# A change to a kernel

A Trainium2 kernel in raw Bass. Each change is traced through the code before it is run; then its result is given, and at the end why.

## The inputs

From the reference program:

~~~python
D_MODEL = 2048
BATCH = 1
SEQ = 256
DEPTH = 2
PLE_DIM = 256
D_A = D_MODEL // 2
A_GROUPS = 8
CONV_A_WIDTH = 31
D_B = D_MODEL // 2
RG_HEADS = 8
RG_HEAD_DIM = D_B // RG_HEADS
CONV_B_WIDTH = 4
RG_C = 8.0
SB_HEADS = 16
SB_HEAD_DIM = D_MODEL // SB_HEADS
BLOCK_Q = 128
D_FF = 4 * D_MODEL
N_EVEN = (DEPTH + 1) // 2
N_ODD = DEPTH // 2
EPS = 1e-6
D_IN_REC = 2 * D_A + 2 * D_B
kernel_name = "hybrid_conformer_rglru_stickbreaking_trunk"
_drawn_inputs = setup_inputs
def setup_inputs(seed: int = 0) -> dict:
    key = jax.random.key(seed)
    ks = jax.random.split(key, 32)
    f32 = jnp.float32
    nrm = lambda k, shape, fan_in: jax.random.normal(k, shape, f32) * (fan_in ** -0.5)
    gain = lambda k, shape: 1.0 + 0.05 * jax.random.normal(k, shape, f32)
    small = lambda k, shape: 0.02 * jax.random.normal(k, shape, f32)
    a_c = jax.random.uniform(ks[16], (N_EVEN, D_B), f32, 0.9, 0.999)
    a0 = a_c ** (1.0 / RG_C)
    rg_lambda = jnp.log(a0) - jnp.log1p(-a0)
    return {
        "x": jax.random.normal(ks[0], (BATCH, SEQ, D_MODEL), f32),
        "p": jax.random.normal(ks[1], (DEPTH, BATCH, SEQ, PLE_DIM), f32),
        "norm_mix_g": gain(ks[2], (DEPTH, D_MODEL)),
        "norm_mlp_g": gain(ks[3], (DEPTH, D_MODEL)),
        "norm_ple_g": gain(ks[4], (DEPTH, D_MODEL)),
        "norm_f_g": gain(ks[5], (D_MODEL,)),
        "w_in_rec": nrm(ks[6], (N_EVEN, D_MODEL, D_IN_REC), D_MODEL),
        "conv_a_w": nrm(ks[7], (N_EVEN, CONV_A_WIDTH, D_A), CONV_A_WIDTH),
        "conv_a_b": small(ks[8], (N_EVEN, D_A)),
        "ln_a_g": gain(ks[9], (N_EVEN, D_A)),
        "ln_a_b": small(ks[10], (N_EVEN, D_A)),
        "conv_b_w": nrm(ks[11], (N_EVEN, CONV_B_WIDTH, D_B), CONV_B_WIDTH),
        "conv_b_b": small(ks[12], (N_EVEN, D_B)),
        "w_rg_a": nrm(ks[13], (N_EVEN, RG_HEADS, RG_HEAD_DIM, RG_HEAD_DIM), RG_HEAD_DIM),
        "b_rg_a": small(ks[14], (N_EVEN, D_B)),
        "w_rg_x": nrm(ks[15], (N_EVEN, RG_HEADS, RG_HEAD_DIM, RG_HEAD_DIM), RG_HEAD_DIM),
        "b_rg_x": small(ks[17], (N_EVEN, D_B)),
        "rg_lambda": rg_lambda,
        "w_out_rec": nrm(ks[18], (N_EVEN, D_A + D_B, D_MODEL), D_A + D_B),
        "w_qkv": nrm(ks[19], (N_ODD, D_MODEL, 3 * D_MODEL), D_MODEL),
        "w_o_attn": nrm(ks[20], (N_ODD, D_MODEL, D_MODEL), D_MODEL),
        "w_mlp_up": nrm(ks[21], (DEPTH, D_MODEL, D_FF), D_MODEL),
        "w_mlp_down": nrm(ks[22], (DEPTH, D_FF, D_MODEL), D_FF),
        "w_ple_proj": nrm(ks[23], (DEPTH, PLE_DIM, D_MODEL), PLE_DIM),
        "w_ple_gate": nrm(ks[24], (DEPTH, D_MODEL, D_MODEL), D_MODEL),
    }
def setup_inputs(seed=0):
    import zlib
    import numpy as np
    out = dict(_drawn_inputs(seed))
    spreads = {}
    factors = {'norm_ple_g': 7.326, 'conv_a_b': 3.157, 'ln_a_b': 6.832, 'b_rg_a': 52.824, 'b_rg_x': 29.04}
    for name, (base, spread) in spreads.items():
        noise = np.random.default_rng([zlib.crc32(name.encode()), seed]).standard_normal(out[name].shape)
        drawn = base * np.exp(spread * noise) if base else spread * noise
        out[name] = __import__('jax').numpy.asarray(drawn.astype(out[name].dtype))
    for name, factor in factors.items():
        out[name] = (out[name] * factor).astype(out[name].dtype)
    return out
~~~

## The kernel

This version passes the check below. Parts that the changes do not touch are left out, as marked.

~~~python
from contextlib import ExitStack
import concourse.bass as bass
from concourse import mybir
P = 128
D = 2048
T = 256
FF = 4 * D
PLE = 256
DA = D // 2
DB = D // 2
CA = 31
CB = 4
DH = 128
NT = D // P
NG = D // T
CHUNK = 1024
NRAW = 4
NSPL = 8
EPS = 1e-6
PAD_A = CA - 1
PAD_B = CB - 1
XRP = PAD_B + T + 1
ALU = mybir.AluOpType
ACT = mybir.ActivationFunctionType
F32 = mybir.dt.float32
F32R = mybir.dt.float32r
AX_X = mybir.AxisListType.X
G_REC, C_REC = 0, 2
C_RG = 8
G_GLU, C_GLU = 8, 34
# ... lines 31 to 34 left out
G_GATE0, C_GATE0 = 104, 359
G_QKV, C_QKV = 112, 391
G_PLE1, C_PLE1 = 136, 487
G_OUT1, C_OUT1 = 144, 492
G_MLP1, C_MLP1 = 152, 524
G_GATE1, C_GATE1 = 216, 780
# ... lines 41 to 49 stand in the diff
LN_G = CONV_A_B + 8
LN_B = LN_G + 8
CONV_B_W = LN_B + 8
CONV_B_B = CONV_B_W + 8 * CB
RG_BA = CONV_B_B + 8
RG_BX = RG_BA + 8
LAMBDA = RG_BX + 8
NPAR = LAMBDA + 8
def trunk(nc, xT, pT, par, w_in, w_rg_a, w_rg_x, w_out, w_qkv, w_o, w_up, w_down, w_proj, w_gate, outT):
    with ExitStack() as ctx:
        def sb(name, shape, dt=F32):
            return ctx.enter_context(nc.sbuf_tensor(name, shape, dt))
        def sem(name):
            return ctx.enter_context(nc.semaphore(name))
# ... lines 64 to 66 left out
        cross = sb("cross", [P, 2, T])
        tv = sb("tv", [P, 2, T])
        nacc = sb("nacc", [P, T])
        rB = sb("rB", [P, T])
# ... lines 71 to 81 left out
        XA = sb("XA", [P, NT, 2, T], F32R)
        with nc.sbuf_tensor("glu", [P, 8, PAD_A + T], F32) as glu, \
                nc.sbuf_tensor("xrp", [P, 2, XRP], F32) as xrp, \
                nc.sbuf_tensor("rest", [P, 8 * 2 * T - 8 * (PAD_A + T) - 2 * XRP], F32), \
                nc.sbuf_tensor("rg", [P, 8, 2, T], F32) as rg:
            pass
        XB = sb("XB", [P, NT, 2, T], F32R)
        with nc.sbuf_tensor("qk0", [P, 2, 2, 2, T], F32R) as qk0, nc.sbuf_tensor("v0", [P, 2, 2, T], F32R) as v0, \
                nc.sbuf_tensor("te", [P, 2, 384], F32) as te:
            pass
        pp = sb("pp", [P, NT, T])
        with nc.sbuf_tensor("wrg", [P, 2, 4, 2, 256], F32R) as wrg:
            pass
        with nc.sbuf_tensor("mlt", [P, 8, T], F32) as mlt, nc.sbuf_tensor("dec", [P, 8, T], F32) as dec:
            pass
        with nc.sbuf_tensor("y", [P, 8, T], F32) as y, nc.sbuf_tensor("y2", [P, T], F32) as y2, \
                nc.sbuf_tensor("dg", [P, NDG, P], F32) as dg, nc.sbuf_tensor("ident", [P, P], F32) as ident:
# ... lines 99 to 104 left out
        ps = ctx.enter_context(nc.psum_tensor("ps", [P, 4, 512], F32))
        Z = ctx.enter_context(nc.psum_tensor("Z", [P, 2, 512], F32))
        O = ctx.enter_context(nc.psum_tensor("O", [P, 2, 512], F32))
# ... lines 108 to 115 left out
        sum_ready = sem("sum_ready")
# ... lines 117 to 138 left out
        dg_used = sem("dg_used")
        conv_taken = sem("conv_taken")
        xr_step = sem("xr_step")
        xr_hi = sem("xr_hi")
        xr_tiles = sem("xr_tiles")
        gr_scaled = sem("gr_scaled")
        gr_ready = sem("gr_ready")
        rg_done = sem("rg_done")
        rg_cross = sem("rg_cross")
        rg_sum = sem("rg_sum")
        rg_act = sem("rg_act")
        rg_vec = sem("rg_vec")
        ln_part = sem("ln_part")
        ln_stat = sem("ln_stat")
        ln_act = sem("ln_act")
        ln_vec = sem("ln_vec")
        qk_scaled = sem("qk_scaled")
        qk_hi = sem("qk_hi")
# ... lines 157 to 175 left out
        out_ready = sem("out_ready")
        stored = sem("stored")
# ... lines 178 to 185 left out
        def bcast(ap, n):
            return ap.unsqueeze(1).broadcast_to([P, n, ap.shape[-1]])
        def par_col(c):
            return params[:, bass.ds(c, 1)]
# ... lines 190 to 193 left out
        def _(sp):
            def load(m, it, src):
                if counts(m - NRAW + 1, it):
                    sp.wait_ge(lo_ready, it * 8 + (m - NRAW + 1))
                sp.dma_start(raw[:, m % NRAW, :, :], src).then_inc(raw_landed[m % NRAW], 16)
# ... lines 199 to 246 left out
            sp.dma_start(params[:, :], par).then_inc(par_landed, 16)
# ... lines 248 to 254 left out
            for j, w in enumerate((w_rg_a, w_rg_x)):
                m = C_RG + j
                sp.wait_ge(lo_ready, m - NRAW + 1)
                dst = raw[:, m % NRAW, :, :].rearrange("p a (b n) -> p (a b) n", b=2)
                sp.dma_start(dst, w[0].rearrange("h i j -> i h j")).then_inc(raw_landed[m % NRAW], 16)
# ... lines 260 to 270 left out
            def load_qkv(s, part, i):
                load_group(C_QKV + 12 * s + 4 * part, i * 3, w_qkv[0], i * 512 + (part * D + 256 * s))
            load_pair(C_QKV, w_qkv[0], (0, D))
            load_qkv(0, 2, 0)
            for part in range(3):
                load_qkv(1, part, 0)
            with sp.Fori(1, 4) as i:
                for s in range(2):
                    for part in range(3):
                        load_qkv(s, part, i)
            load_ple(C_PLE1, 1)
# ... lines 282 to 292 stand in the diff
            pool.memset(onesA[:, :], 1.0 / DA)
            pool.memset(epsb[:, :], EPS)
            pool.memset(y2[:, 0:P], 1.0)
            pool.memset(glu[:, :, 0:PAD_A], 0.0)
            pool.memset(xrp[:, :, 0:PAD_B], 0.0)
# ... lines 298 to 307 left out
        def _(pe):
            def chunk(b, m, it, x, kt0, first, last, tokens_out=False, releases=1):
                pe.wait_ge(lo_ready, it * 8 + (m + 1))
                w = spl[:, m % NSPL, :, :, :]
                for q in range(4):
                    kt, start, stop = kt0 + q, first and q == 0, last and q == 3
                    for o in range(2):
                        c = slice(o * P, (o + 1) * P)
                        if tokens_out:
                            pe.matmul(ps[:, b + o, :], x[:, kt, 0, c], w[:, q, :, :], start=start, stop=False)
                            mm = pe.matmul(ps[:, b + o, 0:256], x[:, kt, 1, c], w[:, q, 0, :], start=False, stop=stop)
                        else:
                            pe.matmul(ps[:, b + o, :], w[:, q, 0, c], x[:, kt, :, :], start=start, stop=False)
                            mm = pe.matmul(ps[:, b + o, 0:256], w[:, q, 1, c], x[:, kt, 0, :], start=False, stop=stop)
                mm.then_inc(chunk_used, releases)
            def gemm(g, gi, m, it, x, tiles=None, rows=(0, 4, 8, 12), tokens_out=False, mid=None):
                if counts(g - 1, gi):
                    pe.wait_ge(sum_ready, gi + (g - 1))
                for j, row in enumerate(rows):
                    if mid is not None and j == len(rows) // 2:
                        mid()
                    if tiles is not None:
                        pe.wait_ge(*tiles[j])
                    chunk(2 * (g % 2), m + j, it, x, row, j == 0, j == len(rows) - 1, tokens_out)
            def first_pair(g, m, x, tiles, stat=None, releases=1, mid=None):
                for j in range(4):
# ... lines 334 to 336 left out
                    for s in range(2):
                        if j == 0 and g + s > 1:
                            pe.wait_ge(sum_ready, g + s - 1)
# ... lines 340 to 343 left out
            def stats(n, columns=False):
# ... lines 345 to 347 left out
                mm = pe.matmul(Z[:, 0, 0:256], onesD[:, :], nacc[:, :], start=True, stop=True)
                if columns:
                    for t in range(2):
                        mm = pe.matmul(Z[:, 0, 256 + t:257 + t], nacc[:, t * P:(t + 1) * P], onesD[:, 0:1],
                                       start=False, stop=True, skip_group_check=True)
                mm.then_inc(stat_ready, 1)
            def after_res(f):
                return [(res_tiles, f + 2 * j + 2) for j in range(4)]
            def ple(g, m, layer, units):
                for u in units:
                    c, b = m + 1 + u // 2, 2 * (u % 2)
                    pe.wait_ge(sum_ready, g + u - 1)
                    pe.wait_ge(lo_ready, c + 1)
                    for k in range(2):
                        x = spl[:, m % NSPL, 2 * layer + k, :, :]
                        for o in range(2):
                            w = spl[:, c % NSPL, 2 * k + u % 2, :, o * P:(o + 1) * P]
                            pe.matmul(ps[:, b + o, :], w[:, 0, :], x, start=(k == 0), stop=False)
                            mm = pe.matmul(ps[:, b + o, 0:256], w[:, 1, :], x[:, 0, :], start=False, stop=(k == 1))
                    if u < 7:
                        mm.then_inc(ple_done, 1)
                    else:
                        mm.then_inc(chunk_used, 5)
            def scores(pr, i, s):
# ... lines 372 to 375 left out
                for e in range(2):
                    for kt, cols, qs in ((0, slice(0, 256), slice(0, 256)), (1, slice(256, 384), slice(P, 256))):
                        kc = slice(kt * P, (kt + 1) * P)
                        for n, (kh, qh) in enumerate(((0, 0), (0, 1), (1, 0))):
                            mm = pe.matmul(Z[:, e, cols], k[:, e, kh, kc], q[:, e, qh, qs],
                                           start=(n == 0 and kt == 0), stop=False, skip_group_check=True)
                mm.then_inc(z_ready, 1)
            def suffix_sums(pr, i):
                pe.wait_ge(soft_split, i * 2 + (pr + 1))
                for e in range(2):
                    for hl in range(2):
                        pe.matmul(Z[:, e, 0:384], ngtri[:, :], ws[:, e, hl, 0:384],
                                  start=False, stop=False, skip_group_check=True)
                        mm = pe.matmul(Z[:, e, P:256], ngone[:, :], ws[:, e, hl, 256:384],
                                       start=False, stop=(hl == 1), skip_group_check=True)
                mm.then_inc(logw_ready, 1)
            def values(pr, i, s):
# ... lines 393 to 397 left out
                for e in range(2):
                    hc = slice(e * P, (e + 1) * P)
                    for kt, cols, wc in ((0, slice(0, 256), slice(0, 256)), (1, slice(P, 256), slice(256, 384))):
                        for n, (vh, wh) in enumerate(((0, 0), (0, 1), (1, 0))):
                            mm = pe.matmul(O[:, e, cols], v[:, kt, vh, hc], ws[:, e, wh, wc],
                                           start=(n == 0 and kt == 0), stop=(n == 2 and kt == 1),
                                           skip_group_check=True)
                mm.then_inc(o_ready, 1)
            def mlp(g, m, x, hid, f_in, norm, u):
# ... lines 407 to 414 left out
                with pe.Fori(1, 4) as f:
# ... lines 416 to 418 left out
                    with pe.Fori(0, 4) as i:
                        for s in range(2):
                            gemm(g + 8 + s, f * 16 + i * 2, m + 32 + 4 * s, f * 8 + i, hid,
                                 [(up_tiles, f * 8 + (u + 2 * j + 2)) for j in range(4)])
            def square(g, m, x, tiles, mid):
                first_pair(g, m, x, tiles, mid=mid)
                with pe.Fori(1, 4) as i:
                    for s in range(2):
                        gemm(g + s, i * 2, m + 4 * s, i, x, tiles)
            def after_norm(g, m, x, f_in, norm):
                first_pair(g, m, x, after_res(f_in), lambda: stats(norm))
                with pe.Fori(1, 4) as i:
                    for s in range(2):
                        gemm(g + s, i * 2, m + 4 * s, i, x)
            pe.wait_ge(consts_ready, 1)
            first_pair(G_REC, 0, XA, after_res(0), lambda: stats(0), releases=3)
            def rg_head(pair, j):
                B = (Z, O)[j]
                if j == 0:
                    pe.wait_ge(xr_tiles, pair + 1)
                if pair > 0:
                    pe.wait_ge(rg_sum, 2 * pair + j - 1)
                for a in range(2):
                    x, w = XB[:, 8 + 2 * pair + j, :, :], wrg[:, a, pair, :, j * P:(j + 1) * P]
                    pe.matmul(B[:, a, :], w[:, 0, :], x, start=True, stop=False)
                    mm = pe.matmul(B[:, a, 0:256], w[:, 1, :], x[:, 0, :], start=False, stop=True)
                mm.then_inc(rg_done, 1)
            pe.wait_ge(lo_ready, C_RG + 2)
            for i in range(1, 4):
                for s in range(2):
                    gemm(G_REC + 2 * i + s, 0, C_REC + 8 * i + 4 * s, 0, XA)
# ... lines 450 to 459 stand in the diff
            gemm(G_GLU, 0, C_GLU, 0, XA)
            pe.wait_ge(rg_sum, 8)
# ... lines 462 to 471 stand in the diff
            for s in range(NG):
# ... lines 473 to 479 stand in the diff
                    gemm(G_OUTA + s, i * 4, C_OUTA + 2 * s, i, XB, [(ya_tiles, 1), (ya_tiles, 2)], (0, 4))
            mlp(G_MLP0, C_MLP0, XA, XB, 8, 1, 0)
            after_norm(G_GATE0, C_GATE0, XA, 16, 2)
            def pair(s, i, first):
                g, m = G_QKV + 3 * s, C_QKV + 12 * s
                if first:
                    first_pair(g, m, XB, after_res(24), lambda: stats(3, columns=True))
                else:
                    gemm(g, i * 6, m, i * 3, XB)
                    gemm(g + 1, i * 6, m + 4, i * 3, XB, mid=lambda: suffix_sums(s - 1, i))
                gemm(g + 2, i * 6, m + 8, i * 3, XB, tokens_out=True,
                     mid=None if first else lambda: values(s - 1, i, (s - 1) % 2))
# ... lines 492 to 504 left out
        def _(act):
            def copy(out, in_, scale=1.0):
                return act.activation(out, in_, ACT.Copy, scale=scale)
            def split(m, it=0):
                if m < CHUNKS:
                    act.wait_ge(raw_landed[m % NRAW], it * (16 * 8 // NRAW) + 16 * (m // NRAW + 1))
                    if counts(m - NSPL + 1, it):
                        act.wait_ge(chunk_used, it * 8 + (m - NSPL + 1))
                    copy(spl[:, m % NSPL, :, 0, :], raw[:, m % NRAW, :, :]).then_inc(hi_ready, 1)
# ... lines 514 to 516 left out
            def split_rg(j):
                m = C_RG + j
                act.wait_ge(raw_landed[m % NRAW], 16 * (m // NRAW + 1))
                copy(wrg[:, j, :, 0, :], raw[:, m % NRAW, :, :]).then_inc(hi_ready, 1)
            def take_cross(g, gi, ready):
                if counts(g, gi):
                    act.wait_ge(sum_ready, gi + g)
                act.wait_ge(*ready)
                b = 2 * (g % 2)
                copy(cross[:, :, :], ps[:, b:b + 2, 256:512]).then_inc(cross_copied, 1)
            def group_done(m, it):
                return chunk_used, it * 8 + (m + 4)
# ... lines 529 to 545 left out
            def squares(t0):
                act.activation(tv[:, :, :], h[:, bass.ds(t0, 2), :], ACT.Square).then_inc(sq_ready, 1)
# ... lines 548 to 563 left out
            def up(g, gi, m, it, u, t0, hid, norm_n=None, first=False):
# ... lines 565 to 570 left out
                copy(hid[:, bass.ds(t0, 2), 0, :], tv[:, :, :]).then_inc(up_hi, 1)
            def gate(g, gi, m, it, k, hidx, t0, n, X, norm_n=None, first=False):
# ... lines 573 to 578 left out
                act.activation(tv[:, :, :], tv[:, :, :], ACT.Sigmoid).then_inc(gate_sig, 1)
# ... lines 580 to 645 left out
                elif f < 7:
                    split(5 + f)
            def round_x(c):
                act.wait_ge(xr_step, c * 9 + 9)
                copy(XB[:, bass.ds(c * 2 + 8, 2), 0, :], pp[:, bass.ds(c * 2, 2), :]).then_inc(xr_hi, 1)
            def gelu_gate(c):
                act.wait_ge(gr_scaled, c + 1)
                act.activation(pp[:, bass.ds(c * 2 + 8, 2), :], tv[:, :, :], ACT.Gelu_apprx_tanh).then_inc(gr_ready, 1)
            def head_cross(pair, j, sums):
                act.wait_ge(rg_done, pair * 2 + (j + 1))
                act.wait_ge(*sums)
                copy(cross[:, :, :], (Z, O)[j][:, :, 256:512]).then_inc(rg_cross, 1)
            def head_sigmoids(pair):
                act.wait_ge(rg_sum, pair * 2 + 2)
                for j in range(2):
                    for a, bias in enumerate((RG_BA, RG_BX)):
                        o = rg[:, bass.ds(pair * 2 + j, 1), a, :]
                        r = act.activation(o, o, ACT.Sigmoid, bias=par_col(pair * 2 + (bias + j)))
                r.then_inc(rg_act, 1)
            def rec_pair(c):
                m = C_REC + NSPL
                for q in range(4):
                    split(m + q, c)
                if not isinstance(c, int):
                    act.wait_ge(rg_sum, c * 2 - 2)
                take_cross(G_REC, c * 2, group_done(C_REC, c))
                for q in range(4, 6):
                    split(m + q, c)
                if not isinstance(c, int):
                    head_sigmoids(c - 2)
                round_x(c)
                head_cross(c - 1, 0, (sum_ready, c * 2 + 1))
                for q in range(6, 8):
                    split(m + q, c)
                act.wait_ge(rg_sum, c * 2 - 1)
                take_cross(G_REC + 1, c * 2, group_done(C_REC + 4, c))
                head_cross(c - 1, 1, (sum_ready, c * 2 + 2))
                gelu_gate(c)
            for m in range(12, 15):
                split(m)
            take_cross(G_REC, 0, (chunk_used, 7))
            norm(0)
            split(15)
            take_cross(G_REC + 1, 0, (chunk_used, 8))
            round_x(0)
            gelu_gate(0)
            for m in range(16, 18):
                split(m)
            rec_pair(1)
            with act.Fori(2, 4) as c:
                rec_pair(c)
            head_sigmoids(2)
            head_cross(3, 0, (rg_sum, 6))
            head_cross(3, 1, (rg_sum, 7))
            head_sigmoids(3)
            def rg_exp():
                act.wait_ge(rg_act, 4)
                act.wait_ge(lam_chain, LAM_STEPS)
                for t in range(8):
                    r = act.activation(dec[:, t, :], rg[:, t, 0, :], ACT.Exp, scale=nlamc[:, t:t + 1])
                r.then_inc(rg_act, 1)
            def rg_tanh():
                for t in range(8):
                    r = act.activation(mlt[:, t, :], rg[:, t, 0, :], ACT.Tanh, scale=lamc[:, t:t + 1])
                r.then_inc(rg_act, 1)
            def glu_gate(c):
                act.wait_ge(glu_scaled, c + 1)
                act.activation(tv[:, :, :], tv[:, :, :], ACT.Sigmoid).then_inc(glu_sig, 1)
            rg_exp()
            split(C_GLU + NSPL)
            rg_tanh()
            split(C_GLU + NSPL + 1)
            split(C_GLU + NSPL + 2)
            split(C_GLU + NSPL + 3)
            take_cross(G_GLU, 0, group_done(C_GLU, 0))
            act.wait_ge(rg_vec, 3)
            act.activation(mlt[:, :, :], mlt[:, :, :], ACT.Sqrt).then_inc(rg_act, 1)
# ... lines 723 to 739 stand in the diff
                        copy(XB[:, 8:16, 0, :], pp[:, 0:8, :]).then_inc(rg_act, 1)
                    if q % 4 == 3:
                        take_cross(G_GLU + q // 4, c * 2, group_done(C_GLU + q - 3, c))
                glu_gate(c)
            act.wait_ge(rg_vec, 5)
            glu_pair(1)
            with act.Fori(2, 4) as c:
                glu_pair(c)
            def ple_cross(g, m, layer, units):
                for u in units:
# ... lines 750 to 756 stand in the diff
                    act.activation(nacc[:, :], Z[:, 0, 0:256], ACT.Sqrt, bias=epsb[:, :]).then_inc(ln_act, 1)
                take_cross(G_OUTB + s, 0, (chunk_used, C_OUTB + 2 * s + 2))
                if s == 5:
                    act.wait_ge(ln_vec, 1)
                    act.activation(dec[:, :, :], y[:, :, :], ACT.Square).then_inc(ln_act, 1)
            ple_cross(G_PLE0, C_PLE0, 0, (0,))
            for k in range(2):
                act.wait_ge(ln_vec, 3 + k)
                for t in range(4 * k, 4 * k + 4):
                    r = act.activation(y[:, t, :], y[:, t, :], ACT.Silu, scale=par_col(LN_G + t), bias=par_col(LN_B + t))
# ... lines 767 to 771 left out
                copy(XB[:, 4 * k:4 * k + 4, 0, :], y[:, 4 * k:4 * k + 4, :]).then_inc(ln_act, 1)
# ... lines 773 to 783 left out
            def soft_abs(pr, i):
                act.wait_ge(z_ready, i * 2 + (pr + 1))
                act.activation(te[:, :, :], Z[:, :, 0:384], ACT.Abs).then_inc(z_abs, 1)
            def soft_exp(pr, i):
# ... lines 788 to 790 left out
                act.activation(te[:, :, :], te[:, :, :], ACT.Ln, bias=1.0).then_inc(z_log, 1)
            def soft_round(pr, i):
                act.wait_ge(soft_ready, i * 2 + (pr + 1))
                copy(ws[:, :, 0, :], tl[:, :, :]).then_inc(soft_hi, 1)
# ... lines 795 to 797 left out
            def weights_round(pr, i):
                act.wait_ge(w_ready, i * 2 + (pr + 1))
                copy(ws[:, :, 0, :], tl[:, :, :]).then_inc(w_hi, 1)
            def out_round(pr, i):
                act.wait_ge(o_ready, i * 2 + (pr + 1))
                copy(XA[:, bass.ds(i * 4 + 2 * pr, 2), 0, :], O[:, :, 0:256]).then_inc(o_hi, 1)
            def qkv(part, s, i, first=False):
# ... lines 805 to 820 left out
                act.wait_ge(qk_scaled, i * 6 + (3 * s + part + 1))
                out = vv[s][:, :, 0, :] if part == 2 else qk[s][:, part, :, 0, :]
                copy(out, tv[:, :, :]).then_inc(qk_hi, 1)
# ... lines 824 to 847 left out
        def _(dve):
            def split(m, it=0):
                if m < CHUNKS:
                    dve.wait_ge(hi_ready, it * 8 + (m + 1))
                    s = spl[:, m % NSPL, :, :, :]
                    dve.tensor_tensor(s[:, :, 1, :], raw[:, m % NRAW, :, :], s[:, :, 0, :].bitcast(F32),
                                      ALU.subtract).then_inc(lo_ready, 1)
# ... lines 855 to 876 left out
            def take_sum(g, gi, out=None):
                b = 2 * (g % 2)
                dve.wait_ge(cross_copied, gi + (g + 1))
                dve.tensor_tensor(tv[:, :, :] if out is None else out, cross[:, :, :], ps[:, b:b + 2, 0:256],
                                  ALU.add).then_inc(sum_ready, 1)
            def scaled(g, gi, out, done):
                dve.wait_ge(sum_ready, gi + (g + 1))
                dve.tensor_tensor(out, tv[:, :, :], bcast(rB[:, :], 2), ALU.mult).then_inc(done, 1)
# ... lines 885 to 896 left out
            def fold(f):
                dve.wait_ge(sq_ready, f + 1)
                dve.tensor_tensor(tv[:, 0, :], tv[:, 0, :], tv[:, 1, :], ALU.add).then_inc(sq_folded, 1)
                dve.wait_ge(sq_folded, f * 2 + 1)
                dve.tensor_tensor(nacc[:, :], nacc[:, :], tv[:, 0, :], ALU.add).then_inc(sq_folded, 1)
# ... lines 902 to 909 left out
            def add_h(hidx, t0, first=False):
                if not first:
                    dve.wait_ge(res_ready, hidx - 7)
                ht = h[:, bass.ds(t0, 2), :]
                dve.tensor_tensor(ht, ht, tv[:, :, :], ALU.add).then_inc(res_ready, 1)
# ... lines 915 to 919 left out
            def up(g, gi, m, it, u, t0, hid, norm_n=None, first=False):
# ... lines 921 to 923 left out
                dve.wait_ge(sum_ready, gi + (g + 1))
                dve.scalar_tensor_tensor(out=tv[:, :, :], in0=tv[:, :, :], scalar=0.0, in1=bcast(rB[:, :], 2),
                                         op0=ALU.max, op1=ALU.mult).then_inc(up_relu, 1)
                dve.wait_ge(up_hi, u + 1)
                lo_of(hid, t0, 2, tv[:, :, :]).then_inc(up_tiles, 1)
                dve.wait_ge(up_tiles, u + 1)
            def down(g, gi, m, it, hidx, t0, first=False, later=0, steps={}):
                group(g, gi, m, it, first, later, steps)
                dve.wait_ge(sum_ready, gi + (g + 1))
                add_h(hidx, t0)
            def gate(g, gi, m, it, k, f, hidx, t0, n, X, norm_n=None, first=False):
# ... lines 935 to 942 left out
                dve.tensor_tensor(tv[:, :, :], tv[:, :, :], pp[:, bass.ds(t0, 2), :], ALU.mult).then_inc(gate_mul, 1)
# ... lines 944 to 1018 left out
            def short_conv(c):
                for n in range(2 * CB):
# ... lines 1021 to 1025 left out
                    if k == 0:
                        r = dve.tensor_scalar(o, x, w, par_col(t + CONV_B_B), ALU.mult, ALU.add)
                    else:
                        r = dve.scalar_tensor_tensor(out=o, in0=x, scalar=w, in1=o, op0=ALU.mult, op1=ALU.add)
                    r.then_inc(xr_step, 1)
            def x_value(c):
                take_sum(G_REC, c * 2)
                if isinstance(c, int) and c == 0:
                    norm(0)
                scaled(G_REC, c * 2, xrp[:, :, PAD_B:PAD_B + T], xr_step)
                short_conv(c)
            def x_rest(c):
                dve.wait_ge(xr_hi, c + 1)
                lo_of(XB, c * 2 + 8, 2, pp[:, bass.ds(c * 2, 2), :]).then_inc(xr_tiles, 1)
            def gate_value(c):
                take_sum(G_REC + 1, c * 2)
                scaled(G_REC + 1, c * 2, tv[:, :, :], gr_scaled)
            def head_sum(pair, j):
                dve.wait_ge(rg_cross, pair * 2 + (j + 1))
                dve.tensor_tensor(rg[:, bass.ds(pair * 2 + j, 1), :, :], cross[:, :, :].unsqueeze(1),
                                  (Z, O)[j][:, :, 0:256].unsqueeze(1), ALU.add).then_inc(rg_sum, 1)
            def rec_pair(c):
                period(C_REC, c)
                dve.wait_ge(gr_ready, c)
                x_value(c)
                for q in range(4, 6):
                    split(C_REC + NSPL + q, c)
                x_rest(c)
                head_sum(c - 1, 0)
                for q in range(6, 8):
                    split(C_REC + NSPL + q, c)
                gate_value(c)
                head_sum(c - 1, 1)
            for m in range(12, 15):
                split(m)
            x_value(0)
            split(15)
            gate_value(0)
            x_rest(0)
            for m in range(16, 18):
                split(m)
            dve.wait_ge(lam_exp, 1)
            link(dve.tensor_scalar(s2, e_, 2.0, None, ALU.add))
            link(dve.reciprocal(s2, s2))
            link(dve.tensor_tensor(s1, e_, s2, ALU.mult))
            link(dve.tensor_tensor(s2, s1, s1, ALU.mult))
            link(dve.tensor_scalar(poly, s2, 1.0 / 17, None, ALU.mult))
            for k in (15, 13, 11, 9, 7, 5, 3):
                link(dve.scalar_tensor_tensor(out=poly, in0=poly, scalar=1.0 / k, in1=s2, op0=ALU.add, op1=ALU.mult))
            link(dve.scalar_tensor_tensor(out=poly, in0=poly, scalar=1.0, in1=s1, op0=ALU.add, op1=ALU.mult))
            link(dve.tensor_scalar(s2, lam, 0.0, -1.0, ALU.min, ALU.mult))
            link(dve.scalar_tensor_tensor(out=s1, in0=poly, scalar=2.0, in1=s2, op0=ALU.mult, op1=ALU.add))
            link(dve.tensor_scalar(lamc[:, :], s1, 8.0, None, ALU.mult))
            link(dve.tensor_scalar(nlamc[:, :], s1, -8.0, None, ALU.mult))
            assert steps[0] == LAM_STEPS
            with dve.Fori(1, 4) as c:
                rec_pair(c)
            head_sum(3, 0)
            head_sum(3, 1)
            def glu_value(c):
                take_sum(G_GLU, c * 2)
                scaled(G_GLU, c * 2, glu[:, bass.ds(c * 2, 2), PAD_A:], glu_val)
                dve.wait_ge(glu_val, c + 1)
            def glu_gate(c, meanwhile=None):
                take_sum(G_GLU + 1, c * 2)
                scaled(G_GLU + 1, c * 2, tv[:, :, :], glu_scaled)
                if meanwhile is not None:
                    meanwhile()
                dve.wait_ge(glu_sig, c + 1)
                gl = glu[:, bass.ds(c * 2, 2), PAD_A:]
                dve.tensor_tensor(gl, gl, tv[:, :, :], ALU.mult).then_inc(glu_ready, 1)
                dve.wait_ge(glu_ready, c + 1)
            r_, i_ = rg[:, :, 0, :], rg[:, :, 1, :]
            dve.wait_ge(gr_ready, 4)
            dve.wait_ge(rg_act, 4)
            dve.tensor_tensor(i_, i_, pp[:, 0:8, :], ALU.mult).then_inc(rg_vec, 1)
            split(C_GLU + NSPL)
            dve.wait_ge(rg_act, 6)
            dve.tensor_tensor(r_, dec[:, :, :], dec[:, :, :], ALU.mult).then_inc(rg_vec, 1)
            split(C_GLU + NSPL + 1)
            dve.wait_ge(rg_vec, 2)
            dve.scalar_tensor_tensor(out=mlt[:, :, :], in0=r_, scalar=1.0, in1=mlt[:, :, :],
                                     op0=ALU.add, op1=ALU.mult).then_inc(rg_vec, 1)
# ... lines 1109 to 1111 left out
            split(C_GLU + 4 + NSPL)
            dve.wait_ge(rg_act, 7)
            dve.tensor_tensor(i_, i_, mlt[:, :, :], ALU.mult).then_inc(rg_vec, 1)
            split(C_GLU + 4 + NSPL + 1)
            dve.wait_ge(rg_vec, 4)
            for t in range(8):
                r = dve.tensor_tensor_scan(rg[:, t, 0, :], dec[:, t, :], rg[:, t, 1, :], 0.0, ALU.mult, ALU.add)
            r.then_inc(rg_vec, 1)
            split(C_GLU + 4 + NSPL + 2)
            split(C_GLU + 4 + NSPL + 3)
            glu_gate(0)
# ... lines 1123 to 1129 stand in the diff
                    o = (first, y2t)[n % 2]
                    if n < CA:
                        x, w = glu[:, bass.ds(pair * 2, 1), n:n + T], par_col(pair * (2 * CA) + (CONV_A_W + n))
                    if n >= 2:
                        dve.wait_ge(conv_step, base + step(n - 2 if n < CA else n - 1) + 1)
                    if n == 0:
                        r = dve.tensor_scalar(o, x, w, par_col(pair * 2 + CONV_A_B), ALU.mult, ALU.add)
                    elif n == 1:
                        r = dve.tensor_scalar(o, x, w, None, ALU.mult)
                    elif n < CA:
                        r = dve.scalar_tensor_tensor(out=o, in0=x, scalar=w, in1=o, op0=ALU.mult, op1=ALU.add)
# ... lines 1141 to 1147 stand in the diff
                        r = dve.tensor_scalar(second, x, w, par_col(pair * 2 + (1 + CONV_A_B)), ALU.mult, ALU.add)
                    else:
# ... lines 1150 to 1156 stand in the diff
                second = y[:, bass.ds(pair * 2 + 1, 1), :]
                dve.tensor_tensor(second, second, O[:, 0:1, 0:256], ALU.add).then_inc(conv_taken, 1)
            def glu_pair(c):
                for q in range(8):
                    conv(c - 1, c * CSTEPS - CSTEPS, q)
                    split(C_GLU + NSPL + q, c)
                    if q == 3:
                        glu_value(c)
                    if isinstance(c, int) and q == 2:
                        dve.wait_ge(rg_vec, 5)
                        dve.tensor_tensor(pp[:, 0:8, :], r_, pp[:, 8:16, :], ALU.mult).then_inc(rg_vec, 1)
                    if isinstance(c, int) and q == 6:
                        dve.wait_ge(rg_act, 8)
                        lo_of(XB, 8, 8, pp[:, 0:8, :]).then_inc(yb_tiles, 1)
# ... lines 1171 to 1177 left out
            for s in range(NG):
# ... lines 1179 to 1186 left out
                dve.wait_ge(sum_ready, G_OUTB + s + 1)
                add_h(H_OUTB + s, 2 * s, first=True)
                if s == 3:
                    conv_end(3)
                    dve.wait_ge(conv_taken, 4)
                    dve.tensor_reduce(nacc[:, :], y[:, :, :].rearrange("p t n -> p n t"), AX_X,
                                      ALU.add).then_inc(ln_part, 1)
                elif s == 4:
                    dve.wait_ge(ln_stat, 1)
                    dve.tensor_tensor(y[:, :, :], y[:, :, :], bcast(Z[:, 0, 0:256], 8), ALU.subtract).then_inc(ln_vec, 1)
                elif s == 5:
                    dve.wait_ge(ln_act, 1)
                    dve.tensor_reduce(nacc[:, :], dec[:, :, :].rearrange("p t n -> p n t"), AX_X,
                                      ALU.add).then_inc(ln_part, 1)
            dve.wait_ge(ln_vec, 2)
            for k in range(2):
                yk = y[:, 4 * k:4 * k + 4, :]
                dve.tensor_tensor(yk, yk, bcast(nacc[:, :], 4), ALU.mult).then_inc(ln_vec, 1)
                ple_sums(G_PLE0, (k,))
            ple_sums(G_PLE0, (2,))
            for k in range(2):
                dve.wait_ge(ln_act, 4 + 2 * k)
                lo_of(XB, 4 * k, 4, y[:, 4 * k:4 * k + 4, :]).then_inc(ya_tiles, 1)
# ... lines 1210 to 1213 left out
            with dve.Fori(0, 2) as i:
                for s in range(4):
                    take_sum(G_OUTA + s, i * 4)
                    split(C_OUTA + 2 * s + NSPL, i)
                    dve.wait_ge(sum_ready, i * 4 + (G_OUTA + s + 1))
# ... lines 1219 to 1224 left out
            def keep_earlier_keys(done):
                d = tl[:, :, :].rearrange("p e (b n) -> p e b n", n=P)[:, :, 0:3:2, :]
                dve.tensor_tensor(d, d, mask[:, :].unsqueeze(1).unsqueeze(1).broadcast_to([P, 2, 2, P]),
                                  ALU.mult).then_inc(done, 1)
            def soft_sum(pr, i):
                dve.wait_ge(z_log, i * 2 + (pr + 1))
                dve.scalar_tensor_tensor(out=tl[:, :, :], in0=z, scalar=0.0, in1=te[:, :, :],
                                         op0=ALU.max, op1=ALU.add).then_inc(soft_raw, 1)
# ... lines 1233 to 1248 left out
            def out_rest(pr, i):
                dve.wait_ge(o_hi, i * 2 + (pr + 1))
                lo_of(XA, i * 4 + 2 * pr, 2, O[:, :, 0:256]).then_inc(att_tiles, 1)
            def qkv(part, s, i, first=False):
# ... lines 1253 to 1267 left out
                dve.wait_ge(sum_ready, i * 6 + (g + 1))
                if part == 0:
                    dve.scalar_tensor_tensor(out=tv[:, :, :], in0=tv[:, :, :], scalar=float(DH) ** -0.5,
                                             in1=bcast(rB[:, :], 2), op0=ALU.mult, op1=ALU.mult).then_inc(qk_scaled, 1)
                elif part == 1:
                    dve.tensor_tensor(tv[:, :, :], tv[:, :, :], bcast(rB[:, :], 2), ALU.mult).then_inc(qk_scaled, 1)
# ... lines 1274 to 1277 left out
                dve.wait_ge(qk_hi, i * 6 + (3 * s + part + 1))
                X = vv[s] if part == 2 else qk[s][:, part, :, :, :]
                lo_of(X, 0, 2, tv[:, :, :]).then_inc(qk_split, 1)
                dve.wait_ge(qk_split, i * 6 + (3 * s + part + 1))
# ... lines 1282 to 1296 left out
            weights_rest(7, 0)
            period(C_PLE1 + 2, 0, 3)
            out_groups(G_OUT1, C_OUT1, H_OUT1, 32, 4, XB, {
                4: lambda: out_rest(7, 0)})
            mlp(G_MLP1, C_MLP1, 32, H_MLP1, 4, XA, 40, 5, XB)
# ... lines 1302 to 1310 stand in the diff
def kernel(x, p, norm_mix_g, norm_mlp_g, norm_ple_g, norm_f_g, w_in_rec, conv_a_w, conv_a_b, ln_a_g, ln_a_b,
           conv_b_w, conv_b_b, w_rg_a, b_rg_a, w_rg_x, b_rg_x, rg_lambda, w_out_rec, w_qkv, w_o_attn,
           w_mlp_up, w_mlp_down, w_ple_proj, w_ple_gate):
    import numpy as np
    import concourse.bacc as bacc
    from concourse.bass_utils import run_bass_kernel_spmd
    norms = [norm_mix_g[0], norm_mlp_g[0], norm_ple_g[0], norm_mix_g[1], norm_mlp_g[1], norm_ple_g[1], norm_f_g]
    taps_a = np.asarray(conv_a_w)[0].reshape(CA, 8, P).transpose(2, 1, 0).reshape(P, 8 * CA)
# ... lines 1319 to 1330 left out
    out = nc.dram_tensor("outT", (D, T), F32, kind="ExternalOutput").ap()
    trunk(nc, outT=out, **aps)
    r = run_bass_kernel_spmd(nc, [{f"in_{k}": v for k, v in ins.items()}], core_ids=[0])
    return np.ascontiguousarray(r.results[0]["outT"].T)[None]
~~~

## The check

Each version is built for the chip and then run in the instruction-level simulator with its race detector on. The run must end, and the outputs must be finite and agree with the reference within bounds. A version can fail by a data race, a semaphore race, a deadlock, NaN or inf, wrong values, a read of memory that it has not written, or a refusal by the build. The simulator fills memory that was never written with NaN and refuses most reads of bytes that still belong to an earlier tile. The race detector takes semaphore waits and drains, with what follows from them, as order. Queue order serves between TensorE's matmuls and transposes, except in the row-tile case below; on another engine it does not order a compute instruction's write after an earlier compute instruction's read, whatever the distance. It also counts as data races, when nothing orders them, two engines on one PSUM bank and 32-partition quadrant, reads included; two matmuls from different row tiles of one tiling mode into one bank and quadrant; and two Pool instructions in which different Q7 cores both read or both write the same 16 partitions, the cores being counted from each operand's start partition. A wait on an engine's compute instruction covers its earlier compute instructions. Most reads of SBUF or PSUM bytes last written under another tensor's name are refused, padding included.

## Change 1, to the kernel above

~~~diff
--- before.py
+++ after.py
@@ -41,9 +41,11 @@
 CHUNKS = 812
 H_OUTB, H_OUTA, H_MLP0, H_GATE0, H_OUT1, H_MLP1, H_GATE1 = 0, 8, 16, 48, 56, 64, 96
 NDG = 14
-CA_PE = 24
-CSTEPS = 39
+CA_PE = 31
+CA_VE = CA - CA_PE
+CSTEPS = CA + 1 + CA_VE
 LAM_STEPS = 17
+OUT_PARTS = ((0, 4), (4, 8), (8, 12), (12, 14), (14, 16))
 GAIN = 0
 CONV_A_W = GAIN + 7 * NT
 CONV_A_B = CONV_A_W + 8 * CA
@@ -282,11 +284,11 @@
             square(C_OUT1, w_o[0])
             mlp(1, C_MLP1)
             square(C_GATE1, w_gate[1])
-            for q in range(4):
-                sp.wait_ge(out_ready, q + 1)
-                sp.dma_start(outT[4 * q * P:(4 * q + 4) * P, :].rearrange("(t p) n -> p t n", p=P),
-                             h[:, 4 * q:4 * q + 4, :]).then_inc(stored, 16)
-            sp.wait_ge(stored, 64)
+            for k, (t0, t1) in enumerate(OUT_PARTS):
+                sp.wait_ge(out_ready, k + 1)
+                sp.dma_start(outT[t0 * P:t1 * P, :].rearrange("(t p) n -> p t n", p=P),
+                             h[:, t0:t1, :]).then_inc(stored, 16)
+            sp.wait_ge(stored, 16 * len(OUT_PARTS))
         @block.gpsimd
         def _(pool):
             pool.memset(onesD[:, :], 1.0 / D)
@@ -450,10 +452,10 @@
                     rg_head(i - 1, s)
             rg_head(3, 0)
             rg_head(3, 1)
-            def conv(pair, count, tap, n):
-                if tap == 0:
+            def conv(pair, count, part, parts):
+                if part == 0:
                     pe.wait_ge(glu_ready, pair + 1)
-                for k in range(tap, tap + n):
+                for k in range(part * CA_PE // parts, (part + 1) * CA_PE // parts):
                     pe.wait_ge(dg_ready, count + (k + 1))
                     pe.matmul(O[:, 0, 0:256], dg[:, k % NDG, :], glu[:, bass.ds(pair * 2 + 1, 1), k:k + T],
                               start=(k == 0), stop=(k == CA_PE - 1), skip_group_check=True).then_inc(dg_used, 1)
@@ -462,10 +464,10 @@
             gemm(G_GLU + 1, 0, C_GLU + 4, 0, XA)
             with pe.Fori(1, 4) as c:
                 for s in range(2):
-                    def taps(tap):
-                        conv(c - 1, c * CA_PE - CA_PE, tap, 8)
-                    gemm(G_GLU + s, c * 2, C_GLU + 4 * s, c, XA, mid=None if s == 0 else lambda: taps(8))
-                    taps(16 * s)
+                    def taps(part):
+                        conv(c - 1, c * CA_PE - CA_PE, part, 3)
+                    gemm(G_GLU + s, c * 2, C_GLU + 4 * s, c, XA, mid=None if s == 0 else lambda: taps(1))
+                    taps(2 * s)
             def ln_mean(n):
                 pe.wait_ge(ln_part, n)
                 pe.matmul(Z[:, 0, 0:256], onesA[:, :], nacc[:, :], start=True, stop=True).then_inc(ln_stat, 1)
@@ -473,7 +475,7 @@
                 gemm(G_OUTB + s, 0, C_OUTB + 2 * s, 0, XB, [(yb_tiles, 1)] * 2, (8, 12),
                      mid={5: lambda: ln_mean(1), 7: lambda: ln_mean(2)}.get(s))
                 if s < 4:
-                    conv(3, 3 * CA_PE, 6 * s, 6)
+                    conv(3, 3 * CA_PE, s, 4)
             ple(G_PLE0, C_PLE0, 0, range(8))
             with pe.Fori(0, 2) as i:
                 for s in range(4):
@@ -723,17 +725,17 @@
             period(C_GLU + 4, 0)
             take_cross(G_GLU + 1, 0, group_done(C_GLU + 4, 0))
             glu_gate(0)
-            def tap_matrices(pair, count, tap, n):
-                if tap == 0 and (not isinstance(pair, int) or pair > 0):
+            def tap_matrices(pair, count, part, parts):
+                if part == 0 and (not isinstance(pair, int) or pair > 0):
                     act.wait_ge(dg_used, count)
-                for k in range(tap, tap + n):
+                for k in range(part * CA_PE // parts, (part + 1) * CA_PE // parts):
                     if k >= NDG:
                         act.wait_ge(dg_used, count + (k + 1 - NDG))
                     act.activation(dg[:, k % NDG, :], ident[:, :], ACT.Copy,
                                    scale=par_col((pair * 2 + 1) * CA + (CONV_A_W + k))).then_inc(dg_ready, 1)
             def glu_pair(c):
                 for q in range(8):
-                    tap_matrices(c - 1, c * CA_PE - CA_PE, 3 * q, 3)
+                    tap_matrices(c - 1, c * CA_PE - CA_PE, q, 8)
                     split(C_GLU + NSPL + q, c)
                     if isinstance(c, int) and q == 4:
                         act.wait_ge(rg_vec, 6)
@@ -750,7 +752,7 @@
                     take_cross(g + u, 0, (ple_done, 7 * layer + u + 1) if u < 7 else (chunk_used, m + 5))
             for s in range(NG):
                 if s < 4:
-                    tap_matrices(3, 3 * CA_PE, 6 * s, 6)
+                    tap_matrices(3, 3 * CA_PE, s, 4)
                 period(C_OUTB + 2 * s, 0, 2)
                 if s == 7:
                     act.wait_ge(ln_stat, 2)
@@ -1123,7 +1125,7 @@
             def conv(pair, base, q):
                 first, y2t, second = y[:, bass.ds(pair * 2, 1), :], y2[:, :].unsqueeze(1), y[:, bass.ds(pair * 2 + 1, 1), :]
                 def step(n):
-                    return n + n // 4
+                    return n + min(n // 4, CA_VE)
                 if q == 0:
                     dve.wait_ge(glu_ready, pair + 1)
                 for n in range(4 * q, 4 * q + 4):
@@ -1141,7 +1143,7 @@
                     else:
                         r = dve.tensor_tensor(first, first, y2t, ALU.add)
                     r.then_inc(conv_step, 1)
-                if q < 7:
+                if q < CA_VE:
                     k = CA_PE + q
                     x, w = glu[:, bass.ds(pair * 2 + 1, 1), k:k + T], par_col(pair * (2 * CA) + (CONV_A_W + CA + k))
                     if q == 0:
@@ -1150,7 +1152,7 @@
                         dve.wait_ge(conv_step, base + 5 * q)
                         r = dve.scalar_tensor_tensor(out=second, in0=x, scalar=w, in1=second, op0=ALU.mult, op1=ALU.add)
                     r.then_inc(conv_step, 1)
-                else:
+                if q == 7:
                     dve.wait_ge(conv_step, base + CSTEPS)
             def conv_end(pair):
                 dve.wait_ge(dg_used, pair * CA_PE + CA_PE)
@@ -1302,9 +1304,9 @@
             gates(G_GATE1, C_GATE1, 8, 48, H_GATE1, 5, 6, None)
             norm(6)
             dve.wait_ge(out_scaled, 8)
-            for q in range(4):
-                hq = h[:, 4 * q:4 * q + 4, :]
-                dve.tensor_tensor(hq, hq, bcast(rB[:, :], 4), ALU.mult).then_inc(out_ready, 1)
+            for t0, t1 in OUT_PARTS:
+                ht = h[:, t0:t1, :]
+                dve.tensor_tensor(ht, ht, bcast(rB[:, :], t1 - t0), ALU.mult).then_inc(out_ready, 1)
 def _columns(a, n):
     import numpy as np
     return np.asarray(a).reshape(-1, n, P).transpose(2, 0, 1).reshape(P, -1)
~~~

### Trace

1. The hunks in order.
- Constants: `CA_PE` goes from 24 to 31, `CA_VE = CA - CA_PE` is 0, and `CSTEPS` goes from 39 to 31+1+0 = 32. `OUT_PARTS` has five ranges over 16 tiles.
- SP tail: five stores from `h`, on `out_ready` and `stored`.
- PE `conv`: taps are now `part * CA_PE // parts` up to the next part, on `dg`, `glu`, `O[:, 0, 0:256]`, `dg_ready`, `dg_used`.
- PE loop: three parts per pair, the middle one inside the second gemm.
- PE OUTB loop: four parts for pair 3.
- ACT `tap_matrices`: the same splitting, eight parts in `glu_pair` and four in the OUTB loop.
- DVE `step(n)`: now `n + min(n // 4, CA_VE)`.
- DVE second-tile branch: guard `q < 7` becomes `q < CA_VE`, and the final wait becomes `if q == 7`.
- DVE tail: five scalings of `h`, each raising `out_ready`.

2. Output parts. The ranges 0-4, 4-8, 8-12, 12-14, 14-16 tile 16 exactly. DVE raises `out_ready` to 1..5 and SP waits for k+1 before store k. The broadcast width is `t1 - t0`, 4 or 2, matching `ht`. Five stores add 80 to `stored`, and the only wait is `16 * len(OUT_PARTS)` = 80. The Trainium skill's DMA page warns that two DMAs sharing a semaphore can meet a partial threshold early; here only the full total is awaited, so the warning does not bite. Closed.

3. Parts of the tap range. With 3 parts: 0..9, 10..19, 20..30. With 8: ends 3, 7, 11, 15, 19, 23, 27, 31. With 4: ends 7, 15, 23, 31. Each covers 31 taps once. Counts: `c * CA_PE - CA_PE` gives 0, 31, 62 and `3 * CA_PE` is 93, so both `dg_ready` and `dg_used` advance 31 per pair. The greatest read end is k+T = 30+256 = 286 = `PAD_A + T`, within `glu`. The scale column `(pair * 2 + 1) * CA + CONV_A_W + 30` stays in that tile's taps.

4. Does the 14-slot `dg` ring deadlock in the pair loop? For c=1, count 0:
- ACT q=0..2 builds k=0..10 without a ring wait. At q=3, k=14 waits for `dg_used` 1. PE reaches tap 0 after the first gemm, whose four chunks were split one pair earlier (the splits here are `C_GLU + NSPL + q`). PE part 0 needs `dg_ready` 10, already given by q=2.
- q=4 builds 15..18 and needs `dg_used` up to 5; q=5 builds 19..22 and needs 9. Part 0 gives 10.
- The split at q=5 needs the sixth chunk of the pair, which PE issues before `mid`. Part 1 needs `dg_ready` 20, given at q=5.
- q=6 builds 23..26 and needs 13; q=7 builds 27..30 and needs 17. Part 1 gives 20, with no need of anything later than q=5.
- Part 2 needs 31, given by q=7.
No cycle. For c=2 and c=3, part 0 on ACT waits for `dg_used` of `count`, 31 or 62, which the preceding pair reaches.

5. The ring in the OUTB loop, count 93. s=0 builds 0..6. s=1 builds 7..14, k=14 needing 94, which part 0 gives after the gemm of s=0. s=2 builds 15..22 and needs up to 102; part 1 gives 93+15 = 108. s=3 builds 23..30 and needs up to 110; part 2 gives 116. The gemm of s=2 needs the sum of s=0, whose cross ACT takes at s=0, before its s=2 taps. No cycle. `conv_end(3)` waits for 3*31+31 = 124, which is the total.

6. DVE first-tile chain. `step(n)` is n + min(n//4, 0) = n. Each q issues four steps and nothing extra, giving 32 per pair, matching `CSTEPS` = 32; bases in `glu_pair` are 0, 32, 64. At n=2 the wait is base+1, the completion of n=0 on the same accumulator. At n=30 it is base+29, covering n=28. At n=31, `step(n - 1) + 1` is base+31, covering n=30 and, as a wait covers earlier instructions of the engine, n=29 in `y2`. At q=7 the wait is base+32. The chain holds.

7. Who starts the second tile? Formerly q=0 ran `dve.tensor_scalar(second, x, w, par_col(pair * 2 + (1 + CONV_A_B)), ALU.mult, ALU.add)`, which both wrote `y[:, pair * 2 + 1]` for the first time and added its bias. Its guard is now `if q < CA_VE:`, that is `q < 0`. For q=0 it is false; for q=3 false; for q=7 false. Nothing in the branch is ever emitted, including the initialising write.

8. Is that tile still read? `conv_end` waits for `dg_used`, then runs `dve.tensor_tensor(second, second, O[:, 0:1, 0:256], ALU.add)`, with `second = y[:, bass.ds(pair * 2 + 1, 1), :]`. The diff's hunk ends on the `dg_used` wait and the next kernel line is this one, so no initialisation is hidden between them. For pair 0 this reads `y[:, 1, :]` as `in0`.

9. Could another write have filled it? The even-tile chain writes `y[:, pair * 2]`: tiles 0, 2, 4, 6. `y2[:, :]` is a separate tensor. The later writes of all of `y` (the mean subtraction, the multiply, `Silu`) come after `conv_end(3)`. The Pool memset shown is on `y2[:, 0:P]`. Lines 298 to 307 and 1171 to 1177 are left out, but the printed lines gave the odd tiles one initialiser, and it is gone. PE's `start=(k == 0)` initialises `O` only, not the SBUF operand. If `y` shares bytes with an overlay used earlier, the bytes are another tensor's, which the check also refuses.

10. The bias `CONV_A_B` of the odd tiles is now in neither path: the diagonal matmuls sum only taps. Even if `y` were zero, odd tiles would lack a bias (drawn 0.02 scaled by 3.157). That is a second, later fault of values.

11. The other new accesses are legal: the `O` region is unchanged, its group starts at k=0 and stops at k=30, and ACT writes `dg` to SBUF as before.

12. Weighing. The waits, ring and output parts close. The certain fault is the read of `y[:, 1, :]` by pair 0's `conv_end`, on every schedule, before any value reaches `ln_part` or an output. It is met as a read of bytes never written under that name; NaN spreading through the layer norm and the missing bias would be its consequences or come after.

Verdict before the run: it reads memory that it has not written, or goes out of bounds (chance of passing: 3 in 100).

### Result

The version read memory that it had not written, or went out of bounds.

~~~text
RuntimeError: Attempt to read data for sbuf tensor y (id: 37) accessed memory that's potentially conflicting with
  - mlt (line 97, 
~~~

## Trying a fix

Steps 7 to 9 found this fault. The message's tensor y (id 37) is `in0` in `conv_end`; with `CA_VE` 0, its odd tile's bytes still belong to `mlt` (line 97; message cut there). Step 10's missing bias needs the same repair: initialise from `O` plus bias.

~~~diff
--- before.py
+++ after.py
@@ -1158,5 +1158,6 @@
                 dve.wait_ge(dg_used, pair * CA_PE + CA_PE)
                 second = y[:, bass.ds(pair * 2 + 1, 1), :]
-                dve.tensor_tensor(second, second, O[:, 0:1, 0:256], ALU.add).then_inc(conv_taken, 1)
+                dve.tensor_scalar(second, O[:, 0:1, 0:256], par_col(pair * 2 + (1 + CONV_A_B)), None,
+                                  ALU.add).then_inc(conv_taken, 1)
             def glu_pair(c):
                 for q in range(8):
~~~

`conv_end` now only writes the odd tile: 31 taps from `O` plus its bias column. `conv_taken` still rises once per pair, and the `dg_used` wait still guards `O`. The last use of `mlt` is covered by the wait for `rg_vec` 4. The operand form matches other printed scalar calls. The left-out call sites of `conv_end`, or an ordering fault hidden by the first read, remain the main risk, and it looks small. Chance of passing: 88 in 100.

The patched version passed the check.

The run confirms the patch: the patched version passes, though it was not run on a chip. It cures the fault, since `conv_end` now makes each odd tile's first write and adds its bias. Nothing of the change is given up. The branch under `q < CA_VE` stays dead; if `CA_PE` fell below 31 again, `conv_end` would overwrite that branch's taps, so the two places need mending together.

## Why change 1 failed

The deciding rule comes from the check: most reads of SBUF or PSUM bytes last written under another tensor's name are refused. Before the change the vector engine's share of each odd tile was seven taps, under the guard `q < 7`, and its q = 0 instruction wrote each odd tile with the bias before `conv_end` read it. A chip would be harmed as well (not run): by the code, odd tiles would start from leftover `mlt` values and lack their bias.

The trace in hindsight. The forecast was right. Steps 7 and 8 decided it: no initialising write is left, while `conv_end` still reads `second`. The recounts of steps 3 to 6 hold.

Step 12 is false in "NaN spreading through the layer norm": the conflicting bytes had been written by another tensor and were not the NaN of untouched memory.

The result settles step 9's open condition, "If `y` shares bytes with an overlay used earlier". Step 9 also rested on left-out lines for the absence of another initialiser.

To carry over. When a split constant moves the last share of an accumulation off one engine, check whether that share's first instruction also initialised the accumulator and added the bias, and whether its destination is still read afterwards.
